# A change to a kernel

A Trainium2 kernel in raw Bass. Each change is traced through the code before it is run; then its result is given, and at the end why.

## The inputs

From the reference program:

~~~python
D_MODEL = 1024
BATCH = 1
SEQ = 512
DEPTH = 1
DEC_BATCH = 1
DEC_SEQ = 1024
PAST_LEN = 128
H_RET = 8
DK_RET = 64
DV_RET = 64
RET_CHUNK = 128
H_MLA = 4
MLA_Q_RANK = 256
MLA_KV_RANK = 128
MLA_NOPE = 128
MLA_ROPE = 64
MLA_V = 128
Q_BLOCK = 128
ROPE_BASE = 10000.0
D_MIX = H_RET * DV_RET + H_MLA * MLA_V
D_IN = 2 * H_RET * DK_RET + 2 * H_RET * DV_RET + MLA_Q_RANK + MLA_KV_RANK + MLA_ROPE
N_GROUPS = 4
EXPERTS_PER_GROUP = 8
N_EXPERTS = N_GROUPS * EXPERTS_PER_GROUP
TOP_K = 2
D_EXPERT = 512
MOE_BLOCK = 128
EPS = 1e-6
kernel_name = 'hymba_retnet_mla_hmoe_encoder'
_drawn_inputs = setup_inputs
def setup_inputs(seed: int = 0) -> dict:
    key = jax.random.key(seed)
    ks = jax.random.split(key, 20)
    f32 = jnp.float32
    nrm = lambda k, shape, scale: jax.random.normal(k, shape, f32) * scale
    base_decay = -(5.0 + jnp.arange(H_RET, dtype=f32)) * math.log(2.0)
    return {
        'x_prompt': nrm(ks[0], (BATCH, SEQ, D_MODEL), 1.0),
        'x_sample': nrm(ks[1], (DEC_BATCH, DEC_SEQ, D_MODEL), 1.0),
        'g_mix': 1.0 + nrm(ks[2], (DEPTH, D_MODEL), 0.01),
        'w_in': nrm(ks[3], (DEPTH, D_MODEL, D_IN), D_MODEL ** -0.5),
        'ret_log_decay': base_decay[None, None, :] + nrm(ks[4], (DEPTH, 2, H_RET), 0.1),
        'ret_gn_g': 1.0 + nrm(ks[5], (DEPTH, H_RET * DV_RET), 0.01),
        'mla_q_norm_g': 1.0 + nrm(ks[6], (DEPTH, MLA_Q_RANK), 0.01),
        'w_q_up': nrm(ks[7], (DEPTH, MLA_Q_RANK, H_MLA * (MLA_NOPE + MLA_ROPE)), MLA_Q_RANK ** -0.5),
        'mla_kv_norm_g': 1.0 + nrm(ks[8], (DEPTH, MLA_KV_RANK), 0.01),
        'w_kv_up': nrm(ks[9], (DEPTH, MLA_KV_RANK, H_MLA * (MLA_NOPE + MLA_V)), MLA_KV_RANK ** -0.5),
        'w_out': nrm(ks[10], (DEPTH, D_MIX, D_MODEL), D_MIX ** -0.5),
        'g_ffn': 1.0 + nrm(ks[11], (DEPTH, D_MODEL), 0.01),
        'w_router_group': nrm(ks[12], (DEPTH, D_MODEL, N_GROUPS), D_MODEL ** -0.5),
        'w_router_expert': nrm(ks[13], (DEPTH, D_MODEL, N_EXPERTS), D_MODEL ** -0.5),
        'w_exp_gate': nrm(ks[14], (DEPTH, N_EXPERTS, D_MODEL, D_EXPERT), D_MODEL ** -0.5),
        'w_exp_up': nrm(ks[15], (DEPTH, N_EXPERTS, D_MODEL, D_EXPERT), D_MODEL ** -0.5),
        'w_exp_down': nrm(ks[16], (DEPTH, N_EXPERTS, D_EXPERT, D_MODEL), D_EXPERT ** -0.5),
        'g_final': 1.0 + nrm(ks[17], (D_MODEL,), 0.01),
    }
def setup_inputs(seed=0):
    import zlib
    import numpy as np
    out = dict(_drawn_inputs(seed))
    spreads = {}
    factors = {'g_mix': 3.03,
     'ret_gn_g': 5.763,
     'mla_q_norm_g': 8.0,
     'mla_kv_norm_g': 7.256,
     'g_ffn': 3.097,
     'g_final': 5.744}
    for name, (base, spread) in spreads.items():
        noise = np.random.default_rng([zlib.crc32(name.encode()), seed]).standard_normal(out[name].shape)
        drawn = base * np.exp(spread * noise) if base else spread * noise
        out[name] = __import__('jax').numpy.asarray(drawn.astype(out[name].dtype))
    for name, factor in factors.items():
        out[name] = (out[name] * factor).astype(out[name].dtype)
    return out
~~~

## The kernel

This version passes the check below. Parts that the changes do not touch are left out, as marked.

~~~python
from contextlib import ExitStack
import numpy as np
import concourse.bass as bass
from concourse import mybir
F32 = mybir.dt.float32
F32R = mybir.dt.float32r
BF16 = mybir.dt.bfloat16
I32 = mybir.dt.int32
U32 = mybir.dt.uint32
ALU = mybir.AluOpType
ACT = mybir.ActivationFunctionType
AX = mybir.AxisListType
P = 128
D = 1024
KD = D // P
SEQS = ((0, 4), (4, 8))
TILES = 12
TOK = TILES * P
HR, DR = 8, 64
# ... lines 20 to 29 left out
        self.eng, self.sem, self.per, self.base, self.n = eng, sem, per, 0, 0
# ... lines 31 to 35 left out
        ins.then_inc(self.sem, 1)
        self.n += 1
    def settle(self):
        self.eng.wait_ge(self.sem, self.base + self.n)
    def chain(self, ins):
        self.done(ins)
        self.settle()
def pairs(eng, tiles, body):
    for half in (0, 1):
        body(0, half, False)
    with eng.Fori(1, tiles // 2 - 1) as r:
        for half in (0, 1):
            body(r, half, False)
    for half in (0, 1):
        body(tiles // 2 - 1, half, half == 1)
def settle_waits(eng, tick):
    eng.sem_inc(tick, 1)
def three_passes(pe, out, st_hi, st_lo, mv_hi, mv_lo, first, last):
    pe.matmul(out, st_hi, mv_hi, start=first, stop=False)
    pe.matmul(out, st_hi, mv_lo, start=False, stop=False)
    return pe.matmul(out, st_lo, mv_hi, start=False, stop=last)
def phase_sems(nc, ctx):
    sems = []
    def clear():
        nc.clear_and_free_semaphores(sems)
        nc.all_engine_barrier()
    ctx.callback(clear)
    return sems
# ... lines 64 to 70 stand in the diff
        sems = phase_sems(nc, ctx)
        def sem(name):
            return phase_sem(nc, sems, "a_" + name)
        N = TILES
        NST = 6
        HW = DR // 2
        w_hi, w_lo = sb("w_hi", [P, 3, KD, 512], F32R), sb("w_lo", [P, 3, KD, 512], F32R)
        x_sb = sb("x_sb", [P, 2, D])
        xT_hi, xT_lo = sb("xT_hi", [P, 2, D], F32R), sb("xT_lo", [P, 2, D], F32R)
        late = sb("late", [P, NST, 512])
        st = sb("st", [P, N, HR, DR])
        wqT = sb("wqT", [P, HR, P])
        dmat = sb("dmat", [P, 2, HR // 2, P])
        rope_sb = sb("rope_sb", [P, N, 2, DR])
        part1, part2 = sb("part1", [P, 512]), sb("part2", [P, 512])
        tok = sb("tok", [P, HR, 2, DR])
        kv = sb("kv", [P, 2, 1024])
        qd, qs = sb("qd", [P, HR, P]), sb("qs", [P, HR, P])
        c_tok, ct = sb("c_tok", [P, 512]), sb("ct", [P, 512])
        gn_row, gq_row, gkv_row = sb("gn_row", [P, RW]), sb("gq_row", [P, QRANK]), sb("gkv_row", [P, KVRANK])
        ident = sb("ident", [P, P])
        g_col, eps = sb("g_col", [P, KD]), sb("eps", [P, 1])
        index, rate, wk = sb("index", [P, 4]), sb("rate", [P, 2, HR]), sb("wk", [P, 2, HR])
        rate2, dec = sb("rate2", [P, HR]), sb("dec", [P, HR])
        ssq, root, rstd = sb("ssq", [P, N]), sb("root", [P, N]), sb("rstd", [P, N])
        cssq, croot, crs = sb("cssq", [P, 2]), sb("croot", [P, 2]), sb("crs", [P, 2])
        c_junk = [sb("c_junk0", [P, QRANK], BF16), sb("c_junk1", [P, KVRANK], BF16)]
        kr1, kr2 = sb("kr1", [P, DR]), sb("kr2", [P, DR])
        vm, var, ort, rs = (sb(n, [P, HR]) for n in ("vm", "var", "ort", "rs"))
        k_tok = tok[:].rearrange("p h a d -> p (h a d)")[:, 0:512]
        stage = [late[:, i] for i in range(NST)]
        gate = [late[:, i] for i in range(2)]
        sc = late[:, 2:4].rearrange("p a (b i) -> p a b i", b=HR // 2)
        o_sb, retT = late[:, 4], late[:, 5]
        early = qd[:].rearrange("p h i -> p (h i)")
        junk = early[:, 0:512].bitcast(BF16)
        dist = early[:, 512:768].rearrange("p (a i) -> p a i", a=2)
        dtmp = early[:, 768:896]
        spans = early[:, 896:1024]
        kw = qs[:].rearrange("p h (a d) -> p h a d", a=2)
        bank = [ctx.enter_context(nc.psum_tensor(f"a_p{i}", [P, 512], F32)) for i in range(8)]
        pK, pV, pX, pT, pS = bank[0:2], bank[2:4], bank[4:6], bank[6], bank[7]
        pQ, pG, pC, pO = bank[0], bank[1], bank[2], bank[3]
        V, K, Q, C, G = range(5)
        COLS = {Q: (0, RW), K: (RW, RW), V: (2 * RW, RW), G: (3 * RW, RW), C: (4 * RW, CW)}
        SLOT = {K: 0, V: 1, Q: 2, G: 0, C: 1}
        def piece(m):
            g, k = m // KD, m % KD
            c0, w = COLS[g]
            return k, slice(c0, c0 + w), w_hi[:, SLOT[g], k, 0:w], w_lo[:, SLOT[g], k, 0:w], stage[m % NST][:, 0:w]
        s_const, s_tabs, s_eps = sem("const"), sem("tabs"), sem("eps")
# ... lines 122 to 127 stand in the diff
        s_pk, s_turn, s_krot, s_kw, s_kt, s_ktev = (sem(n) for n in ("pk", "turn", "krot", "kw", "kt", "ktev"))
        s_own, s_ownev, s_scan, s_zero = sem("own"), sem("ownev"), sem("scan"), sem("zero")
        s_kvst = [sem("kvst0"), sem("kvst1")]
        s_rate, s_exps, s_lin, s_dm, s_wk = sem("rate"), sem("exps"), sem("lin"), sem("dm"), sem("wk")
        s_kv = [sem("kv0"), sem("kv1")]
        s_pq, s_qrot, s_qt, s_qd, s_qs = (sem(n) for n in ("pq", "qrot", "qt", "qd", "qs"))
        s_ps, s_sc, s_o, s_osq, s_var, s_ort, s_rs, s_nrm = (
            sem(n) for n in ("ps", "sc", "o", "osq", "var", "ort", "rs", "nrm"))
        s_ret, s_rt, s_rtev, s_rst = sem("ret"), sem("rt"), sem("rtev"), sem("rst")
        s_pc, s_csq, s_croot, s_cinv, s_crs, s_kr, s_krr, s_ctok, s_ct, s_ctev, s_cst = (
            sem(n) for n in ("pc", "csq", "croot", "cinv", "crs", "kr", "krr", "ctok", "ct", "ctev", "cst"))
        s_pg, s_gate, s_gate2 = sem("pg"), sem("gate"), sem("gate2")
        def last_of(t):
            return any(t == first + tiles - 1 for first, tiles in SEQS)
        def first_of(t):
            return any(t == first for first, _ in SEQS)
        scan_steps = []
        for first, tiles in SEQS:
            for t in range(first, first + tiles):
                if t > first and not last_of(t):
                    scan_steps.append((t, slice(0, DR), t, t + 1))
                if last_of(t):
                    scan_steps += [(t, slice(DR, P), i + 1, i) for i in range(t - 2, first - 1, -1)]
        TAIL = sum(1 for step in scan_steps if step[0] == N - 1)
        def states_ready(t):
            seq_end = next(first + tiles for first, tiles in SEQS if t < first + tiles)
            return 2 * sum(1 for step in scan_steps if step[0] < seq_end)
        block = ctx.enter_context(nc.Block())
        @block.sync
        def _(sp):
            w_v = w_in.rearrange("(p k) n -> p k n", k=KD)
# ... lines 159 to 166 stand in the diff
                    sp.wait_ge(s_wlo, m - NST + 1)
                sp.dma_start(raw, w_v[:, k, cols]).then_inc(s_raw[m % NST], 16)
            def keep_kv(t):
                sp.wait_ge(s_ktev, t + 1)
                sp.wait_ge(s_vc, t + 1)
                sp.dma_start(mid[t][:, 0:1024], kv[:, t % 2, :]).then_inc(s_kvst[t % 2], 16)
            def load_kv(t):
                sp.wait_ge(s_kvst[t % 2], 16 * N // 2)
                if t < 2:
                    sp.wait_ge(s_own, N - 1 + t)
# ... lines 177 to 182 stand in the diff
            for m in range(NST):
                load_w(m)
            load_x(1)
            for m in range(NST, 2 * KD):
                load_w(m)
            load_x(2)
            sp.dma_start(rope_sb[:].rearrange("p t a d -> p t (a d)"),
                         rope.rearrange("t p a d -> p t (a d)")).then_inc(s_const, 16)
            sp.dma_start(dist, dist_d).then_inc(s_tabs, 16)
            sp.dma_start(spans, span_d).then_inc(s_tabs, 16)
            sp.dma_start(index[:], index_d).then_inc(s_tabs, 16)
            sp.dma_start(rate[:].rearrange("p a h -> p (a h)"),
                         log_decay.rearrange("a h -> (a h)").partition_broadcast(P)).then_inc(s_tabs, 16)
            for a in range(2):
                sp.dma_start(rate2[a * DR:(a + 1) * DR, :], log_decay[a].partition_broadcast(DR)).then_inc(s_tabs, 16)
            sp.dma_start(gq_row[:], g_q.partition_broadcast(P)).then_inc(s_tabs, 16)
# ... lines 199 to 217 stand in the diff
            sp.wait_ge(s_cst, 16 * N)
        @block.gpsimd
# ... lines 220 to 226 stand in the diff
            pool.wait_ge(s_tabs, 144)
            def gated(t):
                pool.wait_ge(s_gate, t + 1)
                nc.gpsimd.tensor_tensor(gate[t % 2], gate[t % 2], gn_row[:], ALU.mult).then_inc(s_gate2, 1)
            def finish(t):
                pool.wait_ge(s_nrm, t + 1)
                pool.wait_ge(s_gate2, t + 1)
                nc.gpsimd.tensor_tensor(o_sb, o_sb, gate[t % 2], ALU.mult).then_inc(s_ret, 1)
            def keep(t):
                pool.wait_ge(s_rtev, t + 1)
                pool.dma_start(mixT[t][:, 0:RW], retT).then_inc(s_rst, 16)
            for t in range(N):
                if t >= 2:
                    keep(t - 2)
# ... lines 241 to 246 stand in the diff
            pool.wait_ge(s_rst, 16 * N)
        @block.tensor
        def _(pe):
            def transpose_x(n):
                pe.wait_ge(s_x[n % 2], 16 * (n // 2 + 1))
                if n:
                    pe.wait_ge(s_lo, 2 * n)
                for b in range(2):
                    for j in range(4):
                        k = 4 * b + j
                        ins = pe.transpose(pX[b][:, j * P:(j + 1) * P], x_sb[:, n % 2, k:D:KD], ident[:])
                    ins.then_inc(s_xt, 1)
            def project(g, n, out, ks):
                w = COLS[g][1]
                for k in ks:
                    if n == (0 if g in (V, K) else N):
                        pe.wait_ge(s_wlo, g * KD + k + 1)
                    rows = slice(k * P, (k + 1) * P)
                    ins = three_passes(pe, out[:, 0:w], xT_hi[:, n % 2, rows], xT_lo[:, n % 2, rows],
                                       w_hi[:, SLOT[g], k, 0:w], w_lo[:, SLOT[g], k, 0:w], k == 0, k == KD - 1)
                return ins
            def own_state(t):
                pe.wait_ge(s_krot, t + 1)
                if t:
                    pe.wait_ge(s_ktev, t)
                for j in range(4):
                    ins = pe.transpose(pT[:, j * P:(j + 1) * P], k_tok[:, j * P:(j + 1) * P], ident[:])
                ins.then_inc(s_kt, 1)
# ... lines 275 to 320 left out
                ins.then_inc(s_rt, 1)
            def turn_queries(t, r):
                if r == 0:
                    pe.wait_ge(s_qrot, t + 1)
                    if t >= 2:
                        pe.wait_ge(s_rtev, t - 1)
                    elif t == 1:
                        pe.wait_ge(s_ctev, 1)
                    else:
                        pe.wait_ge(s_ktev, N)
                else:
                    pe.wait_ge(s_qd, 2 * t + 1)
                for j in range(4):
                    h = 4 * r + j
                    ins = pe.transpose(pT[:, j * P:(j + 1) * P], tok[:, h].rearrange("p a d -> p (a d)"), ident[:])
                ins.then_inc(s_qt, 1)
            def turn_latent(t):
                pe.wait_ge(s_ctok, t + 1)
                pe.wait_ge(s_qd, 2 * t + 2)
                for j in range(4):
                    ins = pe.transpose(pT[:, j * P:(j + 1) * P], c_tok[:, j * P:(j + 1) * P], ident[:])
                ins.then_inc(s_ct, 1)
            low, high = range(KD // 2), range(KD // 2, KD)
            pe.wait_ge(s_const, 32)
            transpose_x(0)
            for t in range(N):
                pe.wait_ge(s_lo, 2 * (t + 1))
# ... lines 348 to 354 stand in the diff
                if t >= 2:
                    pe.wait_ge(s_krot, t - 1)
# ... lines 357 to 363 stand in the diff
                    pe.wait_ge(s_krot, N - 1)
                project(Q, n, pQ, range(KD)).then_inc(s_pq, 1)
                if t:
                    scores(t - 1, 0)
                else:
                    own_state(N - 1)
                if t >= 2:
                    turn(t - 2)
                if t:
                    pe.wait_ge(s_ctok, t)
                else:
                    pe.wait_ge(s_vev, N - 1)
                project(C, n, pC, low)
                if t:
                    scores(t - 1, 1)
                project(C, n, pC, high).then_inc(s_pc, 1)
# ... lines 380 to 388 stand in the diff
                else:
                    pe.wait_ge(s_krot, N)
                project(G, n, pG, low)
                if t + 1 < N:
                    turn_queries(t, 1)
                else:
                    scores(t, 0)
                project(G, n, pG, high).then_inc(s_pg, 1)
                if t + 1 == N:
                    scores(t, 1)
                turn_latent(t)
            turn(N - 2)
            outputs(N - 1)
            turn(N - 1)
        @block.scalar
        def _(act):
# ... lines 405 to 410 stand in the diff
                if m < 2 * KD:
                    act.wait_ge(s_raw[m % NST], 16 * (m // NST + 1))
                else:
                    act.wait_ge(s_raw2[m % NST], 16 * ((m - 2 * KD) // NST + 1))
                if m // KD == C:
                    act.wait_ge(s_pv, N)
                if m // KD == G:
                    act.wait_ge(s_pk, N)
                nc.scalar.activation(hi, raw, ACT.Copy, scale=g_col[:, k:k + 1]).then_inc(s_whi, 1)
            def square(t):
                act.wait_ge(s_x[t % 2], 16 * (t // 2 + 1))
                one = slice(t, t + 1)
                if t:
                    act.wait_ge(s_root, t)
                nc.scalar.activation(junk, x_sb[:, t % 2, :], ACT.Square, accum_out=ssq[:, one]).then_inc(s_sq, 1)
                act.wait_ge(s_sq, t + 1)
                nc.scalar.activation(root[:, one], ssq[:, one], ACT.Sqrt, bias=eps[:, 0:1],
                                     scale=1.0 / D).then_inc(s_root, 1)
            def take_values(t):
                act.wait_ge(s_pv, t + 1)
                act.wait_ge(s_rstd, t + 1)
                if t >= 2:
                    act.wait_ge(s_kvst[t % 2], 16 * (t // 2))
                    act.wait_ge(s_own, t - 1)
                nc.scalar.activation(kv[:, t % 2, 512:1024], pV[t % 2][:], ACT.Copy,
                                     scale=rstd[:, t:t + 1]).then_inc(s_vev, 1)
            def take_keys(t):
# ... lines 438 to 448 left out
            def tables():
# ... lines 450 to 453 left out
                for d in range(2):
                    nc.scalar.activation(wk[:, d, :], rate[:, d, :], ACT.Exp, scale=index[:, d:d + 1])
                nc.scalar.activation(dec[:], rate2[:], ACT.Exp, scale=-float(P))
                for h in range(HR):
                    ins = nc.scalar.activation(wqT[:, h, :], spans, ACT.Exp, scale=rate2[:, h:h + 1])
# ... lines 459 to 494 left out
                    act.wait_ge(s_wlo, 5 * KD)
                nc.scalar.activation(o_sb, pO[:], ACT.Square).then_inc(s_osq, 1)
            def root_out(t):
                act.wait_ge(s_var, t + 1)
                nc.scalar.activation(ort[:], var[:], ACT.Sqrt, bias=eps[:, 0:1], scale=1.0 / DR).then_inc(s_ort, 1)
            def take_gate(t):
                act.wait_ge(s_pg, t + 1)
                if t >= 2:
                    act.wait_ge(s_ret, t - 1)
                else:
                    act.wait_ge(s_wlo, 5 * KD)
                nc.scalar.activation(gate[t % 2], pG[:], ACT.Silu, scale=rstd[:, t:t + 1]).then_inc(s_gate, 1)
            def take_latent(t):
                act.wait_ge(s_ct, t + 1)
                if t:
                    act.wait_ge(s_cst, 16 * t)
                nc.scalar.copy(ct[:], pT[:]).then_inc(s_ctev, 1)
            act.wait_ge(s_const, 32)
            act.wait_ge(s_eps, 1)
            hi_of_x(0)
            for m in range(KD):
                split_w(m)
            square(0)
            for m in range(KD, KD + 4):
                split_w(m)
            hi_of_x(1)
            for m in range(KD + 4, 2 * KD):
                split_w(m)
# ... lines 523 to 530 stand in the diff
                elif t == 2:
                    decays()
                take_values(t)
                take_keys(t - 1)
                take_own(t - 1)
                if 3 <= t <= 10:
                    split_w(2 * KD + t - 3)
            for m in range(C * KD, (C + 1) * KD):
                split_w(m)
            for t in range(N):
                if t == 0:
                    take_keys(N - 1)
                    take_own(N - 1)
                    for m in range(G * KD, (G + 1) * KD):
                        split_w(m)
                if t >= 2:
                    take_turned(t - 2)
                latent_norm(t)
# ... lines 549 to 556 stand in the diff
                take_gate(t)
                take_latent(t)
            take_turned(N - 2)
            square_out(N - 1)
            root_out(N - 1)
            take_turned(N - 1)
        @block.vector
        def _(dve):
            def lo_of_x(n):
# ... lines 566 to 571 stand in the diff
                k, _, hi, lo, raw = piece(m)
                dve.wait_ge(s_whi, m + 1)
                nc.vector.scalar_tensor_tensor(out=lo, in0=raw, scalar=g_col[:, k:k + 1], in1=hi.bitcast(F32),
                                               op0=ALU.mult, op1=ALU.subtract).then_inc(s_wlo, 1)
            def invert(t):
                one = slice(t, t + 1)
                dve.wait_ge(s_root, t + 1)
                nc.vector.reciprocal(rstd[:, one], root[:, one]).then_inc(s_rstd, 1)
            def center(t):
                v3 = kv[:, t % 2, 512:1024].rearrange("p (h d) -> p h d", h=HR)
                dve.wait_ge(s_vev, t + 1)
                if t:
                    dve.wait_ge(s_vc, t)
                nc.vector.tensor_reduce(vm[:], v3, AX.X, ALU.add).then_inc(s_vm, 1)
                dve.wait_ge(s_vm, t + 1)
                nc.vector.scalar_tensor_tensor(out=v3, in0=vm[:].unsqueeze(2).broadcast_to([P, HR, DR]),
                                               scalar=-1.0 / DR, in1=v3, op0=ALU.mult, op1=ALU.add).then_inc(s_vc, 1)
            def rotate(n, src):
                t = n % N
                cos, sin = (rope_sb[:, t, a, :].unsqueeze(1).broadcast_to([P, HR, DR]) for a in range(2))
                x3, a3, b3 = (y.rearrange("p (h d) -> p h d", h=HR) for y in (src, part1[:], part2[:]))
                one = rstd[:, t:t + 1]
                dve.wait_ge(s_const, 48)
                dve.wait_ge(s_rstd, t + 1)
                nc.vector.scalar_tensor_tensor(out=a3, in0=x3, scalar=one, in1=cos, op0=ALU.mult, op1=ALU.mult)
                nc.vector.scalar_tensor_tensor(out=b3[:, :, 0:HW], in0=x3[:, :, HW:DR], scalar=one,
                                               in1=sin[:, :, 0:HW], op0=ALU.mult, op1=ALU.mult)
                nc.vector.scalar_tensor_tensor(out=b3[:, :, HW:DR], in0=x3[:, :, 0:HW], scalar=one,
# ... lines 600 to 605 left out
            def turn_keys(t):
                dve.wait_ge(s_pk, t + 1)
# ... lines 608 to 645 left out
            def decays():
                for h in range(HR):
                    if h:
                        dve.wait_ge(s_lin, 2 * h)
                    nc.vector.tensor_scalar(dtmp, dist[:, 0], rate[:, 0, h:h + 1], None, ALU.mult).then_inc(s_lin, 1)
                    dve.wait_ge(s_lin, 2 * h + 1)
                    nc.vector.scalar_tensor_tensor(out=dmat[:, h % 2, h // 2, :], in0=dist[:, 1],
# ... lines 653 to 715 left out
                dve.wait_ge(s_ort, t + 1)
                if t:
                    dve.wait_ge(s_nrm, t)
                nc.vector.reciprocal(rs[:], ort[:]).then_inc(s_rs, 1)
                dve.wait_ge(s_rs, t + 1)
                dve.wait_ge(s_var, t + 1)
                nc.vector.tensor_tensor(o_sb.rearrange("p (h d) -> p h d", h=HR),
                                        pO[:].rearrange("p (h d) -> p h d", h=HR),
                                        rs[:].unsqueeze(2).broadcast_to([P, HR, DR]), ALU.mult).then_inc(s_nrm, 1)
            dve.wait_ge(s_const, 32)
            lo_of_x(0)
            for m in range(KD):
                split_w(m)
            invert(0)
            for m in range(KD, KD + 4):
                split_w(m)
            lo_of_x(1)
            for m in range(KD + 4, 2 * KD):
                split_w(m)
            invert(1)
            center(0)
            for first, tiles in SEQS:
                nc.vector.memset(st[0:DR, first], 0.0)
                nc.vector.memset(st[DR:P, first + tiles - 1], 0.0).then_inc(s_zero, 1)
            dve.wait_ge(s_zero, 2)
            dve.wait_ge(s_tabs, 144)
            for t in range(1, N):
                turn_keys(t - 1)
# ... lines 744 to 751 stand in the diff
                center(t)
                scan(t - 1, 0)
                if 3 <= t <= 10:
                    split_w(2 * KD + t - 3)
            for m in range(C * KD, (C + 1) * KD):
                split_w(m)
            for t in range(N):
                if t == 0:
                    turn_keys(N - 1)
                    weigh_keys(N - 1)
                else:
                    decayed(t - 1, 0)
                turn_queries(t)
                if t:
                    decayed(t - 1, 1)
                else:
                    for m in range(G * KD, (G + 1) * KD):
                        split_w(m)
                latent(t)
# ... lines 771 to 778 stand in the diff
                if t < TAIL // 2:
                    scan(N - 1, t)
            decayed(N - 1, 0)
            decayed(N - 1, 1)
            spread(N - 1)
            normalise(N - 1)
W_QN, W_KT, W_VT, W_QR, W_CAT = 0, 1024, 1536, 2048, 2560
def phase_latent(nc, mid, w_cat, w_out, rope, ident_d, mixT, w_fold):
    SCALE = float(NOPE + ROPE) ** -0.5
    BLK = TILES // 4
    with ExitStack() as ctx:
        def sb(name, shape, dt=F32):
            return ctx.enter_context(nc.sbuf_tensor("c_" + name, shape, dt))
        sems = phase_sems(nc, ctx)
        def sem(name):
            return phase_sem(nc, sems, "c_" + name)
        ident = sb("ident", [P, P])
        angles = sb("angles", [P, TILES, 2, DR])
        work = sb("work", [P, 4096])
        w_hi, w_lo = sb("w_hi", [P, W_CAT], F32R), sb("w_lo", [P, W_CAT], F32R)
        key_hi, key_lo = sb("key_hi", [P, 2, TOK], F32R), sb("key_lo", [P, 2, TOK], F32R)
        v_hi, v_lo = sb("v_hi", [P, TILES, P], F32R), sb("v_lo", [P, TILES, P], F32R)
        q_hi, q_lo = sb("q_hi", [P, HM, TOK], F32R), sb("q_lo", [P, HM, TOK], F32R)
        qr = sb("qr", [P, HM, TOK], F32R)
        pT_hi, pT_lo = sb("pT_hi", [P, 4096], F32R), sb("pT_lo", [P, 4096], F32R)
        part1, part2 = sb("part1", [P, 2, HM, DR]), sb("part2", [P, 2, HM, DR])
        rot = sb("rot", [P, 2, 2, HM, 2 * DR])
        oT = sb("oT", [P, 2, 512])
# ... lines 807 to 841 left out
        def bank_free(u, i):
            for v in range(u - 1, -1, -1):
                if banks(u)[i] in banks(v):
                    return done[v] + banks(v).index(banks(u)[i]) + 1
# ... lines 846 to 848 left out
        def _(sp):
            sp.dma_start(w_raw, w_cat).then_inc(s_w, 16)
            for t in range(3):
                sp.dma_start(stage[t], mid[t][:, M_CT:M_CT + 512]).then_inc(s_ct[t], 16)
            sp.dma_start(ident[:], ident_d).then_inc(s_const, 16)
            sp.dma_start(angles[:].rearrange("p t a d -> p t (a d)"),
                         rope.rearrange("t p a d -> p t (a d)")).then_inc(s_const, 16)
            for t in range(3, TILES):
                sp.wait_ge(s_clo, t - 2)
                sp.dma_start(stage[t % 3], mid[t][:, M_CT:M_CT + 512]).then_inc(s_ct[t % 3], 16)
# ... lines 859 to 866 left out
            for g, (s, h, b) in enumerate(groups):
                sp.wait_ge(s_oev, g + 1)
                sp.dma_start(mixT.rearrange("t p (e i) -> e p t i", e=8)[4 + h][:, 4 * b:4 * b + 4, :],
# ... lines 870 to 1269 left out
def phase_mix(nc, mixT, x_all, w_out, w_fold, g_ffn, w_rg, w_re, ident_d, route_d, blocks_d, x_mid, h_rows, table,
              gates, blocks, n_pairs, s_tick, s_tock, raw, s_raw0, w_exp, shares):
    with ExitStack() as ctx:
# ... lines 1273 to 1275 left out
        def sem(name):
            return phase_sem(nc, sems, "d_" + name)
# ... lines 1278 to 1280 left out
        before, ones = route[:, 2 * NE:2 * NE + P], route[:, 2 * NE + P:]
        stage = sb("stage", [P, 3, D])
        w_hi, w_lo = sb("w_hi", [P, KD, D], F32R), sb("w_lo", [P, KD, D], F32R)
        w_r = sb("w_r", [P, KD, NG + NE])
        g_row = sb("g_row", [P, D])
        eps = sb("eps", [P, 1])
        mx, xr = sb("mx", [P, 2, D]), sb("xr", [P, 2, D])
        mT_hi, mT_lo = sb("mT_hi", [P, 2, D], F32R), sb("mT_lo", [P, 2, D], F32R)
        x2, h_sb, hT = sb("x2", [P, 2, D]), sb("h_sb", [P, 2, D]), sb("hT", [P, D])
        junk = sb("junk", [P, D], BF16)
# ... lines 1291 to 1317 left out
        s_mhi, s_mlo, s_po, s_x2, s_sq, s_root, s_rstd, s_h = (
# ... lines 1319 to 1326 left out
        def _(sp):
            sp.dma_start(ident[:], ident_d).then_inc(s_const, 16)
# ... lines 1329 to 1333 left out
            sp.dma_start(mx[:, 0, :], mixT[0]).then_inc(s_in[0], 16)
            sp.dma_start(xr[:, 0, :], x_all[0]).then_inc(s_xr[0], 16)
# ... lines 1336 to 1341 left out
            def tile(r, half, last):
                t = 2 * r + half
                if not last:
# ... lines 1345 to 1348 left out
                    sp.dma_start(mx[:, 1 - half, :], mixT[t + 1]).then_inc(s_in[1 - half], 16)
# ... lines 1350 to 1352 left out
                    sp.dma_start(xr[:, 1 - half, :], x_all[t + 1]).then_inc(s_xr[1 - half], 16)
# ... lines 1354 to 1357 left out
        def _(pool):
# ... lines 1359 to 1371 left out
            pool.dma_start(x_mid[TILES], x_all[0]).then_inc(s_spare, 16)
# ... lines 1373 to 1401 left out
        def _(pe):
# ... lines 1403 to 1420 left out
            def tile(r, half, last):
# ... lines 1422 to 1426 left out
                for b in range(2):
                    for j in range(4):
                        k = 4 * b + j
                        ins = pe.transpose(pt[:, k * P:(k + 1) * P], h_sb[:, half, k:D:KD], ident[:])
# ... lines 1431 to 1444 left out
        def _(act):
# ... lines 1446 to 1455 left out
            def tile(r, half, last):
# ... lines 1457 to 1459 left out
                nc.scalar.activation(junk[:], x2[:, half, :], ACT.Square, accum_out=ssq[:]).then_inc(s_sq, 1)
                act.wait_ge(s_sq, t + 1)
                nc.scalar.activation(root[:], ssq[:], ACT.Sqrt, bias=eps[:], scale=1.0 / D).then_inc(s_root, 1)
# ... lines 1463 to 1589 left out
def phase_experts(nc, w_exp, ident_d, h_rows, table, shares, blocks, n_pairs, s_tick, raw, s_raw, x_mid, g_final,
                  out):
    KF = FE // P
    with ExitStack() as ctx:
# ... lines 1594 to 1596 left out
        def sem(name):
            return phase_sem(nc, sems, "e_" + name)
# ... lines 1599 to 1602 left out
        xg = [sb(f"xg{i}", [P, D]) for i in range(2)]
        xT_hi, xT_lo = sb("xT_hi", [P, D], F32R), sb("xT_lo", [P, D], F32R)
        act_g, h_sb = sb("act_g", [P, FE]), sb("h_sb", [P, FE])
        hT_hi, hT_lo = sb("hT_hi", [P, FE], F32R), sb("hT_lo", [P, FE], F32R)
        y_sb = [sb(f"y_sb{i}", [P, D]) for i in range(2)]
        part = [sb(f"part{i}", [P, 1]) for i in range(2)]
        gate = [sb(f"gate{i}", [P, 1]) for i in range(2)]
        g_row, eps = sb("g_row", [P, D]), sb("eps", [P, 1])
        ssq, root, rstd = sb("ssq", [P, TILES]), sb("root", [P, TILES]), sb("rstd", [P, TILES])
        x_sum = [raw[:, t // 4, (t % 4) * D:(t % 4 + 1) * D] for t in range(TILES)]
        junk = act_g[:].bitcast(BF16)
        pg, pu = (ctx.enter_context(nc.psum_tensor(f"e_{n}", [P, 512], F32)) for n in ("pg", "pu"))
        px = ctx.enter_context(nc.psum_tensor("e_px", [P, 1024], F32))
        ph = ctx.enter_context(nc.psum_tensor("e_ph", [P, 512], F32))
        py = ctx.enter_context(nc.psum_tensor("e_py", [P, 1024], F32))
# ... lines 1618 to 1627 left out
        s_sq, s_root, s_rstd, s_out, s_kept = (sem(n) for n in ("sq", "root", "rstd", "out", "kept"))
# ... lines 1629 to 1639 left out
        def _(sp):
            sp.dma_start(ident[:], ident_d).then_inc(s_const, 16)
# ... lines 1642 to 1708 left out
        def _(pe):
            pe.wait_ge(s_const, 32)
            def transpose_rows(b, half):
                for j in range(4):
                    k = 4 * b + j
                    ins = pe.transpose(px[:, k * P:(k + 1) * P], xg[half][:, k:D:KD], ident[:])
# ... lines 1715 to 1718 left out
            def step(r, half):
                n = 2 * r + half
                pe.wait_ge(s_xlo, 2 * (n + 1))
                for m, (acc, done) in enumerate(((pg, s_gate), (pu, s_up))):
                    if m == 0:
                        pe.wait_ge(s_h, n)
                    for k in range(KD):
# ... lines 1726 to 1728 left out
                        ins = three_passes(pe, acc[:], xT_hi[:, rows], xT_lo[:, rows], w_hi[:, m, cols],
# ... lines 1730 to 1742 left out
                for k in range(KF):
                    if k % 2 == 0:
                        pe.wait_ge(s_wlo[4 + k // 2], n + 1)
                    for b in range(2):
                        rows, cols = slice(k * P, (k + 1) * P), slice(k * D + b * 512, k * D + (b + 1) * 512)
# ... lines 1748 to 1754 left out
        def _(act):
# ... lines 1756 to 1759 left out
            def rows_hi(n):
                for b in range(2):
                    act.wait_ge(s_xt, 2 * n + b + 1)
                    nc.scalar.copy(xT_hi[:, b * 512:(b + 1) * 512], px[:, b * 512:(b + 1) * 512]).then_inc(s_xhi, 1)
# ... lines 1764 to 1788 left out
            for t in range(TILES):
# ... lines 1790 to 1792 left out
                nc.scalar.activation(junk, x_sum[t], ACT.Square, accum_out=ssq[:, one]).then_inc(s_sq, 1)
                act.wait_ge(s_sq, t + 1)
                nc.scalar.activation(root[:, one], ssq[:, one], ACT.Sqrt, bias=eps[:],
                                     scale=1.0 / D).then_inc(s_root, 1)
        @block.vector
        def _(dve):
# ... lines 1799 to 1802 left out
            def rows_lo(n):
                for b in range(2):
                    cols = slice(b * 512, (b + 1) * 512)
                    dve.wait_ge(s_xhi, 2 * n + b + 1)
                    nc.vector.tensor_tensor(xT_lo[:, cols], px[:, cols], xT_hi[:, cols].bitcast(F32),
# ... lines 1808 to 1842 left out
def tables():
# ... lines 1844 to 1847 left out
    rope = np.stack([np.concatenate([cos, cos], 1), np.concatenate([-sin, sin], 1)], 1)
    j, i = np.arange(P)[:, None], np.arange(P)[None, :]
    n = np.arange(P)
    return {
        "rope": rope.reshape(TILES, P, 2, DR).astype(np.float32),
        "ident": np.eye(P, dtype=np.float32),
        "dist": np.stack([np.maximum(i - j, 0), np.maximum(j - i, 0)], 1).astype(np.float32),
        "index": np.stack([-(P - 1 - n), -n, -(n + 1), -(P - n)], 1).astype(np.float32),
        "spans": np.concatenate([np.broadcast_to(-(n + 1), (DR, P)), np.broadcast_to(-(P - n), (DR, P))],
                                0).astype(np.float32),
        "route": np.concatenate([np.broadcast_to(np.arange(NE), (P, NE)),
                                 np.broadcast_to(np.arange(NE) // EPG, (P, NE)),
                                 (j < i), np.ones((P, P))], 1).astype(np.float32),
        "blocks": np.concatenate([np.arange(NE), np.zeros(MORE + AHEAD), np.arange(NE) * ROWS,
                                  np.zeros(MORE + AHEAD)])[None, :].astype(np.int32),
    }
WEIGHTS = {"g_mix": "g_mix", "w_in": "w_in", "log_decay": "ret_log_decay", "gn_g": "ret_gn_g",
           "g_q": "mla_q_norm_g", "g_kv": "mla_kv_norm_g", "w_out": "w_out", "g_ffn": "g_ffn", "w_rg": "w_router_group", "w_re": "w_router_expert",
           "w_gate": "w_exp_gate", "w_up": "w_exp_up", "w_down": "w_exp_down"}
def latent_weights(w_q_up, w_kv_up):
    q = w_q_up.reshape(QRANK, HM, NOPE + ROPE)
    kv = w_kv_up.reshape(KVRANK, HM, NOPE + VD)
    return np.concatenate([q[:, :, :NOPE].transpose(2, 1, 0).reshape(NOPE, HM * QRANK),
                           kv[:, :, :NOPE].transpose(2, 1, 0).reshape(NOPE, HM * KVRANK),
                           kv[:, :, NOPE:].transpose(2, 1, 0).reshape(VD, HM * KVRANK),
                           q[:, :, NOPE:].reshape(2, P, HM * ROPE).transpose(1, 0, 2).reshape(P, 2 * HM * ROPE)], 1)
def build(nc, d, out):
# ... lines 1875 to 1880 stand in the diff
    h_rows = scratch("h_rows", (ROWS, D))
    shares = scratch("shares", (2 * ROWS, 1))
    table = scratch("table", (NE * ROWS, 2), I32)
# ... lines 1884 to 1890 stand in the diff
        n_pairs = ctx.enter_context(nc.sbuf_tensor("n_pairs", [1, 2], I32))
        raw = ctx.enter_context(nc.sbuf_tensor("raw", [P, 3, 4096], F32))
        s_raw = [ctx.enter_context(nc.semaphore(f"raw{j}")) for j in range(6)]
        w_exp = [d[n].rearrange("e (p k) n -> e p (k n)", p=P) for n in ("w_gate", "w_up", "w_down")]
        phase_mix(nc, mixT, d["x"], d["w_out"], w_fold, d["g_ffn"], d["w_rg"], d["w_re"], d["ident"], d["route"],
                  d["blocks"], x_mid, h_rows.rearrange("(t p) n -> t p n", p=P), table, gates, blocks, n_pairs,
                  s_tick, s_tock, raw, s_raw, w_exp, shares)
        phase_experts(nc, w_exp, d["ident"], h_rows, table, shares, blocks, n_pairs, s_tick, raw, s_raw, x_mid,
                      d["g_final"], out)
def kernel(**inputs):
    import concourse.bacc as _bacc
    from concourse.bass_utils import run_bass_kernel_spmd as _run
    nc = _bacc.Bacc("TRN2", target_bir_lowering=False, num_devices=1)
    x = np.concatenate([np.asarray(inputs["x_prompt"])[0], np.asarray(inputs["x_sample"])[0]], 0)
    arrays = {"x": x.reshape(TILES, P, D), "g_final": inputs["g_final"], **tables()}
    arrays.update({name: np.asarray(inputs[key])[0] for name, key in WEIGHTS.items()})
    arrays["w_cat"] = latent_weights(np.asarray(inputs["w_q_up"])[0], np.asarray(inputs["w_kv_up"])[0])
    arrays = {"in_" + name: np.ascontiguousarray(a) for name, a in arrays.items()}
    d = {name[3:]: nc.dram_tensor(name, a.shape, mybir.dt.from_np(a.dtype), kind="ExternalInput").ap()
         for name, a in arrays.items()}
    out = nc.dram_tensor("out", (TILES, P, D), F32, kind="ExternalOutput").ap()
    build(nc, d, out)
    r = _run(nc, [arrays], core_ids=[0])
    y = r.results[0]["out"].reshape(1, TILES * P, D)
    cut = SEQS[0][1] * P
    return y[:, :cut], y[:, cut:]
~~~

## The check

Each version is built for the chip and then run in the instruction-level simulator with its race detector on. The run must end, and the outputs must be finite and agree with the reference within bounds. A version can fail by a data race, a semaphore race, a deadlock, NaN or inf, wrong values, a read of memory that it has not written, or a refusal by the build. The simulator fills memory that was never written with NaN and refuses most reads of bytes that still belong to an earlier tile. The race detector takes semaphore waits and drains, with what follows from them, as order. Queue order serves between TensorE's matmuls and transposes, except in the row-tile case below; on another engine it does not order a compute instruction's write after an earlier compute instruction's read, whatever the distance. It also counts as data races, when nothing orders them, two engines on one PSUM bank and 32-partition quadrant, reads included; two matmuls from different row tiles of one tiling mode into one bank and quadrant; and two Pool instructions in which different Q7 cores both read or both write the same 16 partitions, the cores being counted from each operand's start partition. A wait on an engine's compute instruction covers its earlier compute instructions. Most reads of SBUF or PSUM bytes last written under another tensor's name are refused, padding included.

## Change 1, to the kernel above

~~~diff
--- before.py
+++ after.py
@@ -64,7 +64,7 @@
 def phase_sem(nc, sems, name):
     sems.append(nc.alloc_semaphore(name))
     return sems[-1]
-def phase_project(nc, x_all, w_in, g_mix, g_q, g_kv, rope, ident_d, log_decay, gn_g, dist_d, index_d, span_d, mid, mixT):
+def phase_project(nc, x_all, w_in, g_mix, g_q, g_kv, rope, ident_d, log_decay, gn_g, dist_d, index_d, span_d, mid, x_turned, mixT):
     with ExitStack() as ctx:
         def sb(name, shape, dt=F32):
             return ctx.enter_context(nc.sbuf_tensor("a_" + name, shape, dt))
@@ -122,6 +122,7 @@
         s_raw, s_raw2 = ([sem(f"{n}{i}") for i in range(NST)] for n in ("raw", "raw2_"))
         s_whi, s_wlo = sem("whi"), sem("wlo")
         s_x = [sem("x0"), sem("x1")]
+        s_xst, s_xl = ([sem(f"{n}{i}") for i in range(2)] for n in ("xst", "xl"))
         s_xt, s_hi, s_lo = sem("xt"), sem("hi"), sem("lo")
         s_sq, s_root, s_rstd = sem("sq"), sem("root"), sem("rstd")
         s_pv, s_vev, s_vm, s_vc = sem("pv"), sem("vev"), sem("vm"), sem("vc")
@@ -159,8 +160,8 @@
             def load_x(n):
                 if n >= 2:
                     sp.wait_ge(s_xt, 2 * (n - 1))
-                    sp.wait_ge(s_sq, min(n - 1, N))
-                sp.dma_start(x_sb[:, n % 2, :], x_all[n % N]).then_inc(s_x[n % 2], 16)
+                    sp.wait_ge(s_sq, n - 1)
+                sp.dma_start(x_sb[:, n % 2, :], x_all[n]).then_inc(s_x[n % 2], 16)
             def load_w(m):
                 k, cols, _, _, raw = piece(m)
                 if m >= NST:
@@ -177,6 +178,10 @@
                 else:
                     sp.wait_ge(s_o, t - 1)
                 sp.dma_start(kv[:, t % 2, :], mid[t][:, 0:1024]).then_inc(s_kv[t % 2], 16)
+            def keep_x(n):
+                sp.wait_ge(s_lo, 2 * (n + 1))
+                sp.dma_start(x_turned[n][:, 0, :], xT_hi[:, n % 2, :].bitcast(F32)).then_inc(s_xst[n % 2], 16)
+                sp.dma_start(x_turned[n][:, 1, :], xT_lo[:, n % 2, :].bitcast(F32)).then_inc(s_xst[n % 2], 16)
             load_x(0)
             sp.dma_start(ident[:], ident_d).then_inc(s_const, 16)
             sp.dma_start(g_col[:], g_mix.rearrange("(p k) -> p k", k=KD)).then_inc(s_const, 16)
@@ -199,19 +204,16 @@
             sp.dma_start(gkv_row[:], g_kv.partition_broadcast(P)).then_inc(s_tabs, 16)
             sp.dma_start(gn_row[:], gn_g.partition_broadcast(P)).then_inc(s_tabs, 16)
             for n in range(N):
-                if n:
+                if n and n + 2 < N:
                     load_x(n + 2)
+                keep_x(n)
                 if n:
                     keep_kv(n - 1)
             keep_kv(N - 1)
             load_kv(0)
             load_kv(1)
             for t in range(N):
-                if t + 2 < N:
-                    load_x(N + t + 2)
-                    if t:
-                        load_kv(t + 1)
-                elif t + 1 < N:
+                if t and t + 1 < N:
                     load_kv(t + 1)
                 sp.wait_ge(s_ctev, t + 1)
                 sp.dma_start(mid[t][:, M_CT:M_CT + 512], ct[:]).then_inc(s_cst, 16)
@@ -220,7 +222,18 @@
         def _(pool):
             nc.gpsimd.memset(eps[:], EPS).then_inc(s_eps, 1)
             w_v = w_in.rearrange("(p k) n -> p k n", k=KD)
+            def fetch_x(t):
+                pool.wait_ge(s_xst[t % 2], 32 * N // 2)
+                if t < 2:
+                    pool.wait_ge(s_pk, N - 1 + t)
+                else:
+                    pool.wait_ge(s_pg, t - 1)
+                pool.dma_start(xT_hi[:, t % 2, :], x_turned[t][:, 0, :]).then_inc(s_xl[t % 2], 16)
+                pool.dma_start(xT_lo[:, t % 2, :], x_turned[t][:, 1, :]).then_inc(s_xl[t % 2], 16)
             for m in range(2 * KD, 5 * KD):
+                if m == 4 * KD + 4:
+                    fetch_x(0)
+                    fetch_x(1)
                 k, cols, _, _, raw = piece(m)
                 pool.wait_ge(s_wlo, m - NST + 1)
                 pool.dma_start(raw, w_v[:, k, cols]).then_inc(s_raw2[m % NST], 16)
@@ -241,6 +254,8 @@
                 if t >= 1:
                     finish(t - 1)
                 gated(t)
+                if t + 2 < N:
+                    fetch_x(t + 2)
             keep(N - 2)
             finish(N - 1)
             keep(N - 1)
@@ -348,7 +363,8 @@
                 if t >= 2:
                     pe.wait_ge(s_vev, t - 1)
                 project(V, t, pV[t % 2], low)
-                transpose_x(t + 1)
+                if t + 1 < N:
+                    transpose_x(t + 1)
                 project(V, t, pV[t % 2], high).then_inc(s_pv, 1)
                 if t:
                     own_state(t - 1)
@@ -357,7 +373,7 @@
                 project(K, t, pK[t % 2], range(KD)).then_inc(s_pk, 1)
             for t in range(N):
                 n = N + t
-                pe.wait_ge(s_lo, 2 * (n + 1))
+                pe.wait_ge(s_xl[t % 2], 32 * (t // 2 + 1))
                 if t:
                     pe.wait_ge(s_qrot, t)
                 else:
@@ -380,9 +396,7 @@
                 turn_queries(t, 0)
                 if t:
                     outputs(t - 1)
-                if t + 1 < N:
-                    transpose_x(n + 1)
-                else:
+                if t + 1 == N:
                     turn_queries(t, 1)
                 if t:
                     pe.wait_ge(s_gate, t)
@@ -405,6 +419,8 @@
             def hi_of_x(n):
                 for b in range(2):
                     act.wait_ge(s_xt, 2 * n + b + 1)
+                    if n >= 2:
+                        act.wait_ge(s_xst[n % 2], 32 * (n // 2))
                     nc.scalar.copy(xT_hi[:, n % 2, b * 512:(b + 1) * 512], pX[b][:]).then_inc(s_hi, 1)
             def split_w(m):
                 k, _, hi, _, raw = piece(m)
@@ -523,8 +539,8 @@
             square(1)
             take_values(0)
             for t in range(1, N):
-                hi_of_x(t + 1)
                 if t + 1 < N:
+                    hi_of_x(t + 1)
                     square(t + 1)
                 if t == 1:
                     tables()
@@ -549,8 +565,6 @@
                 take_queries(t, 0)
                 if t:
                     square_out(t - 1)
-                if t + 1 < N:
-                    hi_of_x(N + t + 1)
                 if t:
                     root_out(t - 1)
                 take_queries(t, 1)
@@ -566,6 +580,8 @@
                 for b in range(2):
                     cols = slice(b * 512, (b + 1) * 512)
                     dve.wait_ge(s_hi, 2 * n + b + 1)
+                    if n >= 2:
+                        dve.wait_ge(s_xst[n % 2], 32 * (n // 2))
                     nc.vector.tensor_tensor(xT_lo[:, n % 2, cols], pX[b][:], xT_hi[:, n % 2, cols].bitcast(F32),
                                             ALU.subtract).then_inc(s_lo, 1)
             def split_w(m):
@@ -744,8 +760,8 @@
                 if t == 1:
                     key_weights()
                 weigh_keys(t - 1)
-                lo_of_x(t + 1)
                 if t + 1 < N:
+                    lo_of_x(t + 1)
                     invert(t + 1)
                 if t == 2:
                     decays()
@@ -771,8 +787,6 @@
                 weigh_queries(t, 0)
                 if t:
                     spread(t - 1)
-                if t + 1 < N:
-                    lo_of_x(N + t + 1)
                 if t:
                     normalise(t - 1)
                 weigh_queries(t, 1)
@@ -1875,6 +1889,7 @@
     def scratch(name, shape, dt=F32):
         return nc.dram_tensor("s_" + name, shape, dt, kind="Internal").ap()
     mid = scratch("mid", (TILES, P, M_W))
+    x_turned = scratch("x_turned", (TILES, P, 2, D))
     mixT = scratch("mixT", (TILES, P, D))
     w_fold = scratch("w_fold", (HM, P, D))
     x_mid = scratch("x_mid", (TILES + 1, P, D))
@@ -1884,7 +1899,7 @@
     with ExitStack() as ctx:
         s_tick, s_tock = (ctx.enter_context(nc.semaphore(n)) for n in ("tick", "tock"))
         phase_project(nc, d["x"], d["w_in"], d["g_mix"], d["g_q"], d["g_kv"], d["rope"], d["ident"], d["log_decay"],
-                      d["gn_g"], d["dist"], d["index"], d["spans"], mid, mixT)
+                      d["gn_g"], d["dist"], d["index"], d["spans"], mid, x_turned, mixT)
         phase_latent(nc, mid, d["w_cat"], d["w_out"], d["rope"], d["ident"], mixT, w_fold)
         gates = ctx.enter_context(nc.sbuf_tensor("gates", [P, TILES, 2], F32))
         blocks = ctx.enter_context(nc.sbuf_tensor("blocks", [1, 2, NBLK], I32))
~~~

### Trace

1. The hunks, in order.
- `phase_project` gains the DRAM argument `x_turned`.
- New semaphores `s_xst[0..1]` and `s_xl[0..1]`.
- `load_x`: `s_sq` wait becomes `n - 1`, source `x_all[n]`.
- New `keep_x(n)` on SP: waits `s_lo`, stores `xT_hi`/`xT_lo` slot `n % 2` to `x_turned[n]`, 32 on `s_xst`.
- SP first loop: `load_x` only for `n + 2 < N`, `keep_x(n)` each trip. Second loop: `load_x` removed.
- New `fetch_x(t)` on Pool: waits `s_xst`, `s_pk` or `s_pg`, loads slot `t % 2`, 32 on `s_xl`. Tiles 0 and 1 are fetched at `m == 36`.
- Pool tile loop: `fetch_x(t + 2)` after `gated(t)`.
- PE first loop: `transpose_x(t + 1)` only for `t + 1 < N`.
- PE second loop: waits `s_xl` in place of `s_lo`.
- PE: `transpose_x(n + 1)` removed, with its waits on `s_x` and `s_lo`.
- ACT `hi_of_x` and DVE `lo_of_x`: wait on `s_xst` for `n >= 2`; calls for n >= 12 removed, with their waits on `s_xt` and `s_hi`.
- `build`: scratch `x_turned` of shape (12, 128, 2, 1024).

2. Counts. `load_x` runs for 0, 1, 2, then n + 2 = 3..11. `transpose_x`, `hi_of_x` and `lo_of_x` run for 0..11, so `s_xt`, `s_hi` and `s_lo` end at 24. `keep_x(11)` waits `s_lo >= 24`, which is reached. Each `s_xst` slot gets six tiles of 32, total 192, and `32 * N // 2` is 192. `load_x(11)` waits `s_sq >= 10`, which `square(9)` gives.

3. Does ACT overwrite a slot that `keep_x` still reads? `hi_of_x(2)` waits `s_xst[0] >= 32` (`keep_x(0)`), `hi_of_x(7)` waits `s_xst[1] >= 96` (tiles 1, 3, 5), `hi_of_x(11)` waits 160 (tiles 1..9). Can later increments fill these counts? `keep_x(n)` waits `s_lo >= 2(n + 1)`, which comes from `lo_of_x(n)`, itself behind the same wait on `s_xst`. No further store on that slot is in flight, so 32k means both DMAs landed. The source is ordered too: `s_lo` follows `s_hi`.

4. Does SP block itself? Trip n issues `load_x(n + 2)`, needing `s_xt >= 2(n + 1)`, that is `transpose_x(n)`, then `keep_x(n)`, then `keep_kv(n - 1)`, needing `s_ktev >= n`. ACT at trip t runs `hi_of_x(t + 1)`, needing `keep_x(t - 1)`, which stands behind `keep_kv(t - 3)`; that needs `take_keys(t - 3)` from ACT trip t - 2. `keep_x(0)` stands behind the table loads, which wait on nothing; `load_x(2)` before them needs `transpose_x(0)` and `square(0)`. No cycle forms.

5. Does Pool block at `m == 36`? `fetch_x(0)` needs `keep_x(10)` and `s_pk >= 11`; `fetch_x(1)` needs `keep_x(11)` and `s_pk >= 12`. `keep_x(11)` stands behind `keep_kv(9)`, served by ACT trip 10. `project(K, 11)` needs `lo_of_x(11)` and `s_krot >= 10`, both from DVE trip 10. Trips 3..10 consume pieces 16..23, all issued before m = 36. Pool reaches m = 35 after `s_wlo >= 30`, the C pieces 24..29, split after the first loop once `s_pv >= 12`. Nothing the fetch waits for needs pieces 36..39, so the queue moves on.

6. Write after read on `xT` slots. `fetch_x(0)` overwrites slot 0, last read by `project(K, 10)`, which makes `s_pk` 11. `fetch_x(1)` waits 12 for tile 11. `fetch_x(t + 2)` waits `s_pg >= t + 1`, raised by `project(G, n, pG, high)` of tile t, the last PE read of that slot. DVE's read of `xT_hi` in `lo_of_x(10)` is covered through `keep_x(10)`. The DRAM read follows the full 192.

7. `s_xl`. PE trip 0 waits 32, trip 5 waits 96 on slot 1, trip 11 waits 192. `fetch_x(t + 2)` follows `s_pg >= t + 1`, which follows PE's wait for trip t, so each count is exact. Pool's `gated(t)` needs `s_gate >= t + 1`, which PE trip t alone feeds; `finish(t)` comes after `fetch_x(t + 2)` but needs only trip t + 1. No deadlock.

8. Operand legality. The fetch has a float32 source and a float32r destination. The Trainium skill, "DMA: Bandwidth & Descriptors", states that a float32r destination counts as a cast and that casts are allowed from GpSimd only; `fetch_x` issues from Pool. The store uses `.bitcast(F32)` on both sides, a plain copy from SP. The values stored were written through float32r outputs, so they come back as the matmuls read them before. Rows are contiguous runs of 4096 bytes. No SBUF is added.

9. The unchanged line in `project`, `n == (0 if g in (V, K) else N)`, still fires since `n = N + t`, and `n % 2 == t % 2` since N is 12.

10. The removed PE block. Which call of `turn_queries(t, 1)` survives? For `t + 1 == N` the early one, for the others the one after `project(G, n, pG, low)`; one per trip as before. `transpose_x(n + 1)` carried `s_lo >= 2(n + 1)`, already met at the head of the trip, and `s_x`, which through `load_x(N + t + 1)` carried only `s_xt`, `s_sq` and earlier SP waits. The G step has its own `s_gate` or `s_krot` wait.

11. The removed `s_lo` wait at the head of trip t implied that DVE had finished all it issued before `lo_of_x(N + t)`: in trip t - 1, `decayed`, `turn_queries`, `latent`, `weigh_queries(t - 1, 0)`, `spread(t - 2)`. Are the banks still guarded? `pQ` has `s_qrot >= t`, `pC` has `s_ctok >= t`, `pG` has `s_gate >= t`, `pT` has `s_rtev`, `s_ctev`, `s_qd`. At t = 0 `pQ` is `pK[0]`, guarded by `s_krot >= 11`, and `pC` is `pV[0]`, guarded by `s_vev >= 11`. `pO` is read by `normalise`; `normalise(t - 2)` stood after the removed `lo_of_x`, so that wait never covered it. The bodies of `scores`, `outputs` and `turn` are left out, including which banks `scores` writes.

12. The removed ACT and DVE waits. `hi_of_x(N + t + 1)` waited on PE's transposes; `root_out(t - 1)` has `s_var`, `take_gate` has `s_pg` and `s_ret`. `lo_of_x` waited on ACT up to `square_out(t - 1)`; `normalise(t - 1)` waits `s_ort`, raised by the later `root_out(t - 1)`, which covers it. In the last first-loop trip `take_values(11)` keeps `s_pv` and `s_rstd`, `center(11)` keeps `s_vev`. `junk` aliases `qd`; its last write, `square(11)`, is unmoved. On SP, `load_kv(t + 1)` keeps `s_o >= t`.

13. Counts match, no cycle appears, and each new access has a wait. The riskiest new access is the Pool write of `xT_hi`/`xT_lo` in `fetch_x`, closed by `pool.wait_ge(s_pg, t - 1)` and, for tiles 0 and 1, `pool.wait_ge(s_pk, N - 1 + t)`. The residual risk is an order lost with the removed `s_lo` waits in bodies left out. The printed lines point to a pass.

Verdict before the run: it passes the check (chance of passing: 70 in 100).

### Result

The version passed the check. It also gave the right result on a Trainium2 chip.

## Why change 1 passed

A near version deadlocked:

~~~text
DeadlockException: Deadlock detected!
simulate(): machine quiescent with 5 timeline(s) still parked — deadlock:
  Core 0: PE waits for PL, PL waits for DVE, DVE waits for PE.
  The program has branches, so an instruction said to be still to come may never run.
  Core 0: PE is stuck at I-1373 (EventSemaphore, just before kernel.py:54): a_xl0 (Sem123) is 0 and must be >= 32. PL I-309 (DMACopy, kernel.py:236) would add 16, but comes 3 instructions after I-303, where PL is stuck; 11 more instructions would add to it.
[cut]
~~~

From that version to this one:

~~~diff
--- before.py
+++ after.py
@@ -223,19 +223,20 @@
             nc.gpsimd.memset(eps[:], EPS).then_inc(s_eps, 1)
             w_v = w_in.rearrange("(p k) n -> p k n", k=KD)
+            def fetch_x(t):
+                pool.wait_ge(s_xst[t % 2], 32 * N // 2)
+                if t < 2:
+                    pool.wait_ge(s_pk, N - 1 + t)
+                else:
+                    pool.wait_ge(s_pg, t - 1)
+                pool.dma_start(xT_hi[:, t % 2, :], x_turned[t][:, 0, :]).then_inc(s_xl[t % 2], 16)
+                pool.dma_start(xT_lo[:, t % 2, :], x_turned[t][:, 1, :]).then_inc(s_xl[t % 2], 16)
             for m in range(2 * KD, 5 * KD):
+                if m == 4 * KD + 4:
+                    fetch_x(0)
+                    fetch_x(1)
                 k, cols, _, _, raw = piece(m)
                 pool.wait_ge(s_wlo, m - NST + 1)
                 pool.dma_start(raw, w_v[:, k, cols]).then_inc(s_raw2[m % NST], 16)
             pool.wait_ge(s_tabs, 144)
-            def fetch_x(t):
-                pool.wait_ge(s_xst[t % 2], 32 * N // 2)
-                if t < 2:
-                    pool.wait_ge(s_pk, N - 1 + t)
-                else:
-                    pool.wait_ge(s_pg, t - 1)
-                pool.dma_start(xT_hi[:, t % 2, :], x_turned[t][:, 0, :]).then_inc(s_xl[t % 2], 16)
-                pool.dma_start(xT_lo[:, t % 2, :], x_turned[t][:, 1, :]).then_inc(s_xl[t % 2], 16)
-            fetch_x(0)
-            fetch_x(1)
             def gated(t):
                 pool.wait_ge(s_gate, t + 1)
~~~

The weakest place is the position of the first two fetches in Pool's queue. PE now opens its second loop with `pe.wait_ge(s_xl[t % 2], 32 * (t // 2 + 1))`, which only Pool's `fetch_x` feeds. Pool's weight loop waits `s_wlo >= m - NST + 1`: 31 at m = 36 and 32 at m = 37, both met by C pieces 24..31. At m = 38 it waits for 33, which needs piece 32, the first G piece. DVE splits the G pieces only after its `turn_queries(0)`, which likely waits for `project(Q, ...)` of trip 0 (its body is not printed).

`if m == 4 * KD + 4:` issues both fetches after a wait of only 30, ahead of that point. The near version issued them after the whole loop. Its message gives the cycle: PE is stuck at I-1373 with `a_xl0` at 0 and needing 32; I-309 would add 16 but stands behind I-303, likely the wait at m = 38; DVE waits for PE. Before the change PE waited on `s_lo`, which Pool did not feed.

The rule comes from the code and the message: an increment queued behind a wait that needs work which its own waiter does only after waiting for that increment never fires.

The trace in hindsight. Step 5 decided it: Pool reaches the fetch after `s_wlo >= 30`, which C pieces 24..29 supply. It did not find the margin, the wait for 33 at m = 38, and step 13 ranked the slot overwrite as riskiest instead.

Step 7 is false in "PE trip t alone feeds": `take_gate(t)` also waits `s_ret >= t - 1` from Pool's `finish(t - 2)`, or `s_wlo >= 40` for t < 2; neither closes a cycle. Step 5 understates what `project(K, 11)` stands behind: `own_state(10)` comes first on PE and waits `s_krot >= 11`, which points to `turn_keys(10)` in DVE trip 11, still ahead of the G pieces. Step 8 is false in "on both sides": only the SBUF source of the store is bitcast, and `x_turned` is float32 already. Step 11 omits the printed ScalarE read of `pO`, `nc.scalar.activation(o_sb, pO[:], ACT.Square)`.

Steps 4 and 5 assumed the left-out bodies of `take_keys` and `turn_keys`; step 11 left `scores`, `outputs` and `turn` open. The race detector found no lost order, and the chip run confirmed step 8's float32r round trip for these inputs.

To carry over. When a change makes one engine wait on a DMA newly issued from another engine's queue, list every wait ahead of that DMA in the queue, with its value at each trip. Check that none needs work that comes after the new wait.
